# A change to a kernel

A Trainium2 kernel in Tile for eight cores. Each change is traced through the code before it is run; then its result is given, and at the end why.

## The inputs

From the reference program:

~~~python
D_MODEL = 2048
BATCH = 1
SEQ = 256
DEPTH = 1
HEAD_DIM = 128
N_HEADS = 4
BRANCH_WIDTH = N_HEADS * HEAD_DIM
N_BRANCHES = 4
DIFF_DIM = HEAD_DIM // 2
IDX_HEADS = 16
IDX_DIM = 64
TOPK_MAX = 256
DILATED_CONFIGS = ((128, 1), (512, 4), (2048, 16))
N_BUCKETS = 32
MAX_DISTANCE = 2048
BLOCK_Q = 128
RMS_EPS = 1e-6
N_BIAS_HEADS = 3 * N_HEADS
QKV_COLS = 3 * BRANCH_WIDTH
IN_SIZES = (N_BRANCHES * BRANCH_WIDTH, N_BRANCHES * D_MODEL, QKV_COLS, IDX_HEADS * IDX_DIM,
            IDX_DIM, IDX_HEADS, QKV_COLS, N_HEADS, QKV_COLS, QKV_COLS)
IN_OFFSETS = tuple(int(o) for o in np.cumsum(IN_SIZES)[:-1])
N_IN = int(sum(IN_SIZES))
kernel_name = 'hybrid_dsa_fox_diff_dilated_gated'
_drawn_inputs = setup_float32
def setup_float32(seed: int = 0) -> dict:
    key = jax.random.key(0)
    ks = jax.random.split(key, 13)
    def nrm(k, shape, scale):
        return scale * jax.random.normal(k, shape, jnp.float32)
    return {
        'x': nrm(ks[0], (BATCH, SEQ, D_MODEL), 1.0),
        'norm_w': 1.0 + nrm(ks[1], (DEPTH, D_MODEL), 0.05),
        'w_in': nrm(ks[2], (DEPTH, D_MODEL, N_IN), D_MODEL ** -0.5),
        'fox_b_f': 4.0 + nrm(ks[3], (DEPTH, N_HEADS), 1.0),
        'diff_lq1': nrm(ks[4], (DEPTH, DIFF_DIM), 0.1),
        'diff_lk1': nrm(ks[5], (DEPTH, DIFF_DIM), 0.1),
        'diff_lq2': nrm(ks[6], (DEPTH, DIFF_DIM), 0.1),
        'diff_lk2': nrm(ks[7], (DEPTH, DIFF_DIM), 0.1),
        'diff_subln_w': 1.0 + nrm(ks[8], (DEPTH, HEAD_DIM), 0.05),
        'w_branch': nrm(ks[9], (DEPTH, N_BRANCHES, BRANCH_WIDTH, D_MODEL), BRANCH_WIDTH ** -0.5),
        'w_out': nrm(ks[10], (DEPTH, D_MODEL, D_MODEL), D_MODEL ** -0.5),
        'rel_bias': nrm(ks[11], (N_BUCKETS, N_BIAS_HEADS), 0.5),
        'final_norm_w': 1.0 + nrm(ks[12], (D_MODEL,), 0.05),
    }
def setup_float32(seed=0):
    import zlib
    import numpy as np
    out = dict(_drawn_inputs(seed))
    spreads = {}
    factors = {'diff_lk1': 7.163, 'diff_lq2': 7.573, 'diff_lk2': 2.886, 'diff_subln_w': 4.313}
    for name, (base, spread) in spreads.items():
        noise = np.random.default_rng([zlib.crc32(name.encode()), seed]).standard_normal(out[name].shape)
        drawn = base * np.exp(spread * noise) if base else spread * noise
        out[name] = jnp.asarray(drawn.astype(out[name].dtype))
    for name, factor in factors.items():
        out[name] = (out[name] * factor).astype(out[name].dtype)
    return out
def setup_inputs():
    return {k: jnp.asarray(v).astype(jnp.bfloat16) for k, v in setup_float32(0).items()}
~~~

## The kernel

This version passes the check below.

~~~python
import math
from contextlib import ExitStack
import ml_dtypes
import numpy as np
import concourse.bass as bass
from concourse import mybir
from concourse.libnrt import ArmIdentity, PhysicalAddress, get_dma_mask_from_physical
from concourse.kernels.custom_comms.mesh import tile_mesh_allgather_device
BF = mybir.dt.bfloat16
F32 = mybir.dt.float32
U16 = mybir.dt.uint16
ALU = mybir.AluOpType
AF = mybir.ActivationFunctionType
AX = mybir.AxisListType
ET = mybir.EngineType
GROUPS = [list(range(8))]
NEG = -1e30
BIG = 1e30
LOW = float(ml_dtypes.bfloat16(-3e38))
KT = 16
SYNC = mybir.DependencyInfo(mybir.DependencyClass.Sync, mybir.DependencyReason.DATA)
def input_shard_spec():
    eight = ("core_a", "core_b", "hbm")
    return {
        "w_branch": (None, None, None, eight),
        "w_out": (None, None, eight),
    }
def _buckets(dist):
    dist = np.maximum(dist, 0)
    d = np.maximum(dist, 16).astype(np.float32)
    large = 16 + (np.log(d / np.float32(16)) / np.float32(math.log(2048 / 16)) * np.float32(16)).astype(np.int32)
    return np.where(dist < 16, dist, np.minimum(large, 31))
def _core_tables():
    cols = np.zeros((8, 128, 16), np.float32)
    addv = np.zeros((8, 2, 512), np.float32)
    dist = 255 - np.arange(512)
    p = np.arange(128)
    for c in range(8):
        b = c // 2
        diff = b == 2
        cols[c, :, 0] = np.where(p < 64, 1.0, 0.0 if diff else 1.0)
        cols[c, :, 1] = np.where(p < 64, 0.0, 1.0 if diff else 0.0)
        cols[c, :, 2] = -(64 ** -0.5) if diff else -(128 ** -0.5)
        cols[c, :, 3] = 0.0 if b == 0 else LOW
        cols[c, :, 4] = 0.8 if diff else 0.0
        cols[c, :, 5] = 0.0 if diff else 1.0
        cols[c, :, 6] = -1.0 if diff else 0.0
        cols[c, :, 7] = 0.0 if b == 1 else -1.0
        cols[c, :, 8] = 1.0 if b == 1 else 0.0
        cols[c, :, 9] = -0.5 if diff else 0.0
        mult = np.ones(512)
        if b == 3:
            mult = (
                (dist <= 128).astype(np.float64)
                + ((dist % 4 == 0) & (dist <= 512))
                + ((dist % 16 == 0) & (dist <= 2048))
            )
        ok = (dist >= 0) & (mult > 0)
        addv[c, :, :] = np.where(ok, -np.log(np.maximum(mult, 1)), BIG)
    onehot = (np.arange(32)[:, None] == _buckets(dist)[None, :]).astype(np.float32)
    bf = ml_dtypes.bfloat16
    hi = addv.astype(bf)
    lo = (addv - hi.astype(np.float32)).astype(bf)
    rows = np.concatenate([np.broadcast_to(onehot.astype(bf), (8, 32, 512)), hi, lo], axis=1)
    return cols, rows
def kernel(tc, ins, outs):
    nc = tc.nc
    bf = ml_dtypes.bfloat16
    tab, rows = _core_tables()
    NT = tab.shape[2]
    tab_d = nc.inline_tensor(tab.reshape(8 * 128, NT), name="core_tab")
    rows_d = nc.inline_tensor(np.ascontiguousarray(rows.reshape(8 * 36, 512)), name="bias_rows")
    pick_d = nc.inline_tensor(np.concatenate([np.eye(2), np.eye(2)]).astype(bf), name="pick")
    ii = np.arange(128)
    mats = np.concatenate(
        [np.eye(128), np.eye(128)[::-1], (ii[:, None] <= ii[None, :]).astype(np.float32), np.ones((128, 128))], axis=1)
    mats_d = nc.inline_tensor(mats.astype(bf), name="mats")
    pid = nc.partition_id()
    par = pid & 1
    b2 = pid >> 1
    why = "arithmetic on the core index"
    qkv0 = b2 * 1536 + ((b2 + 2) // 3) * 1104 + (b2 >> 1) * 4 + par * 256 + 10240
    qkv0 = nc.s_assert_within(qkv0, 10240, 16212, skip_runtime_bounds_check_because=why)
    relc = nc.s_assert_within((b2 - (b2 + 2) // 3) * 4 + par * 2, 0, 10, skip_runtime_bounds_check_because=why)
    x_d = ins["x"][0]
    w_v = ins["w_in"][0].rearrange("(kt p) n -> p kt n", p=128)
    out_d = outs[0][0]
    with ExitStack() as st:
        sb = st.enter_context(tc.tile_pool(name="sb", bufs=1))
        wk = st.enter_context(tc.tile_pool(name="wk", bufs=2))
        pp = st.enter_context(tc.tile_pool(name="pp", bufs=3, space=bass.MemoryType.PSUM))
        pl = st.enter_context(tc.tile_pool(name="pl", bufs=5, space=bass.MemoryType.PSUM))
        dr = st.enter_context(tc.tile_pool(name="dr", bufs=1, space=bass.MemoryType.DRAM))
        st.enter_context(tc.manual_schedule(engines={ET.PE, ET.Activation, ET.DVE, ET.SP}))
        def after(dma, inst):
            tc.add_manual_dep(dma.ins, inst.ins.name, SYNC, reason="pace the weight stream")
        zero = sb.tile([128, 512], BF, name="zero")
        nc.vector.memset(zero[:], 0.0)
        x_sb = sb.tile([128, 2, 2048], BF, name="x_sb", tag="xy")
        x_v = x_d.rearrange("(t p) n -> p t n", p=128)
        def load_x(eng, c):
            eng.dma_start(x_sb[:, :, c * 512:(c + 1) * 512], x_v[:, :, c * 512:(c + 1) * 512])
        nc.scalar.preload_act_table_set("natural_log_exp_and_others")
        mats = sb.tile([128, 512], BF, name="mats")
        nc.scalar.dma_start(mats[:, 0:128], mats_d[:, 0:128])
        load_x(nc.sync, 0)
        nw16 = sb.tile([16, 128], BF, name="nw16")
        nc.scalar.dma_start(nw16[:], ins["norm_w"][0].rearrange("(k p) -> k p", p=128))
        load_x(nc.scalar, 1)
        load_x(nc.scalar, 2)
        idb, flip, upp, ones = (mats[:, i * 128:(i + 1) * 128] for i in range(4))
        upones = mats[:, 256:512]
        w_q = sb.tile([128, KT, 256], BF, name="w_q", tag="wA")
        for c in range(4):
            nc.sync.dma_start(w_q[:, c * 4:c * 4 + 4, :], w_v[:, c * 4:c * 4 + 4, bass.ds(qkv0, 256)])
            if c == 0:
                load_x(nc.sync, 3)
        def load_halves(w, cols, off):
            res = []
            for h in range(2):
                res.append(nc.sync.dma_start(w[:, h * 8:(h + 1) * 8, 0:cols], w_v[:, h * 8:(h + 1) * 8, bass.ds(off, cols)]))
            return res
        w_k = sb.tile([128, KT, 256], BF, name="w_k", tag="wB")
        load_halves(w_k, 256, qkv0 + 512)
        w_m = sb.tile([128, KT, 84], BF, name="w_m")
        nc.sync.dma_start(w_m[:, :, 0:80], w_v[:, :, 12800:12880])
        nc.sync.dma_start(w_m[:, :, 80:84], w_v[:, :, 14416:14420])
        rel = sb.tile([32, 12], BF, name="rel")
        nc.gpsimd.dma_start(rel[:], ins["rel_bias"][:, :])
        ctab = sb.tile([128, NT], F32, name="ctab")
        nc.gpsimd.dma_start(ctab[:], tab_d[bass.ds(pid * 128, 128), :])
        brow = sb.tile([36, 512], BF, name="brow")
        nc.gpsimd.dma_start(brow[:], rows_d[bass.ds(pid * 36, 36), :])
        lsel = sb.tile([36, 2], BF, name="lsel")
        nc.gpsimd.dma_start(lsel[32:36, :], pick_d[:, :])
        fbb = sb.tile([128, 4], BF, name="fbb")
        nc.gpsimd.dma_start(fbb[:], ins["fox_b_f"][0:1, :].to_broadcast([128, 4]))
        subw = sb.tile([1, 128], BF, name="subw")
        nc.gpsimd.dma_start(subw[:], ins["diff_subln_w"][0:1, :])
        lamv = sb.tile([1, 4, 64], BF, name="lamv")
        for i, k in enumerate(("diff_lq1", "diff_lk1", "diff_lq2", "diff_lk2")):
            nc.gpsimd.dma_start(lamv[:, i, :], ins[k][0:1, :])
        cmask = sb.tile([128, 256], BF, name="cmask")
        nc.gpsimd.memset(cmask[:], 0.0)
        nc.gpsimd.affine_select(out=cmask[:, 128:256], in_=cmask[:, 128:256], compare_op=ALU.is_ge, fill=NEG, base=0,
                                pattern=[[-1, 128]], channel_multiplier=1)
        nc.gpsimd.tensor_scalar(cmask[:], cmask[:], ctab[:, 3:4], None, ALU.add)
        eps = sb.tile([128, 1], F32, name="eps")
        nc.vector.memset(eps[:], 1e-6)
        onef = sb.tile([128, 128], F32, name="onef")
        nc.vector.memset(onef[:], 1.0)
        oneb = sb.tile([128, 128], BF, name="oneb")
        nc.vector.memset(oneb[:], 1.0)
        wps = pp.tile([128, 512], F32, name="wps", tag="pp")
        for i in range(6):
            nc.tensor.matmul(wps[:], zero[:, 0:128], zero[:], start=True, stop=True)
        nwp = pl.tile([128, 16], BF, name="nwp", tag="pl")
        nc.tensor.transpose(nwp[:], nw16[:], idb[0:16, 0:16])
        nwT = sb.tile([128, 16], F32, name="nwT")
        nc.vector.tensor_copy(nwT[:], nwp[:])
        xT = [sb.tile([128, 256], BF, name=f"xT{k}") for k in range(KT)]
        ssq = sb.tile([128, 2, 4], F32, name="ssq")
        def mm(ps, w, c0, cn, ks):
            for k in ks:
                nc.tensor.matmul(ps, w[:, k, c0:c0 + cn], xT[k][:], start=(k == 0), stop=(k == KT - 1))
        def mmt(ps, w, t, ks):
            for k in ks:
                nc.tensor.matmul(ps, xT[k][:, t * 128:(t + 1) * 128], w[:, k, :], start=(k == 0), stop=(k == KT - 1))
        psA = [pp.tile([128, 256], F32, name=f"psA{j}", tag="pp") for j in range(2)]
        def qmm(c):
            for j in range(2):
                mm(psA[j][:], w_q, j * 128, 128, range(c * 4, c * 4 + 4))
        for c in range(4):
            ps = pl.tile([128, 4, 256], BF, name="xps", tag="pl")
            for k in range(4):
                for t in range(2):
                    kk = c * 4 + k
                    nc.tensor.transpose(ps[:, k, t * 128:(t + 1) * 128], x_sb[:, t, kk * 128:(kk + 1) * 128], idb)
            for k in range(4):
                nc.vector.tensor_scalar(xT[c * 4 + k][:], ps[:, k, :], nwT[:, c * 4 + k:c * 4 + k + 1], None, ALU.mult)
            for t in range(2):
                junk = wk.tile([128, 512], BF, name="junk", bufs=1)
                nc.scalar.activation(junk[:], x_sb[:, t, c * 512:(c + 1) * 512], AF.Square, accum_out=ssq[:, t, c:c + 1])
            if c > 1:
                qmm(c - 2)
        qmm(2)
        qmm(3)
        ssr = sb.tile([128, 2], F32, name="ssr")
        nc.vector.tensor_reduce(ssr[:], ssq[:], AX.X, ALU.add)
        rs = sb.tile([128, 2], F32, name="rs")
        nc.scalar.activation(rs[:], ssr[:], AF.Ln, bias=eps[:], scale=1.0 / 2048)
        nc.scalar.activation(rs[:], rs[:], AF.Exp, scale=-0.5)
        rh = sb.tile([128, 2, 2], BF, name="rh")
        nc.vector.tensor_copy(rh[:, 0, :], rs[:])
        nc.vector.tensor_tensor(rh[:, 1, :], rs[:], rh[:, 0, :], ALU.subtract)
        dg = sb.tile([128, 2, 2, 128], BF, name="dg")
        for h in range(2):
            nc.vector.tensor_tensor(dg[:, h, :, :], idb.unsqueeze(1).to_broadcast([128, 2, 128]),
                                    rh[:, h, :].unsqueeze(2).to_broadcast([128, 2, 128]), ALU.mult)
        rsH = sb.tile([128, 2], F32, name="rsH")
        nc.vector.tensor_scalar(rsH[:], rs[:], 0.5, None, ALU.mult)
        qT = sb.tile([128, 2, 256], BF, name="qT")
        nc.vector.tensor_scalar(lsel[0:32, :], rel[:, bass.ds(relc, 2)], ctab[0:32, 7:8], None, ALU.mult)
        prs = pl.tile([128, 2, 128], F32, name="prs", tag="pl")
        for h in range(2):
            nc.tensor.matmul(prs[:], oneb[:], dg[:, h, :, :], start=(h == 0), stop=(h == 1))
        rsb = sb.tile([128, 256], F32, name="rsb")
        nc.scalar.copy(rsb[:], prs[:].rearrange("p t f -> p (t f)"))
        for j in range(2):
            full = qT[:, j, :]
            back = bass.AP(tensor=full.tensor, offset=full.offset + 127, ap=[list(full.ap[0]), [128, 2], [-1, 128]])
            nc.vector.scalar_tensor_tensor(back, psA[j][:].rearrange("p (t f) -> p t f", t=2), ctab[:, 2:3],
                                           rsb[:].rearrange("p (t f) -> p t f", t=2), ALU.mult, ALU.mult)
        pf = pl.tile([128, 512], F32, name="pf", tag="pl")
        nc.tensor.matmul(pf[0:2, :], lsel[:], brow[:], start=True, stop=True)
        fv = sb.tile([2, 512], F32, name="fv")
        nc.scalar.copy(fv[:], pf[0:2, :])
        fd = dr.tile([2, 512], F32, name="fd")
        w_iq = sb.tile([128, KT, 128], BF, name="w_iq")
        load_halves(w_iq, 128, pid * 128 + 11776)
        nc.sync.dma_start(mats[:, 128:512], mats_d[:, 128:512])
        nc.sync.dma_start(fd[:], fv[:])
        w_z = sb.tile([128, KT, 256], BF, name="w_z")
        for k in (0, 4):
            nc.sync.dma_start(w_z[:, k:k + 4, :], w_v[:, k:k + 4, bass.ds(pid * 256, 256)])
        bst = sb.tile([128, 2, 256], F32, name="bst")
        nc.sync.dma_start(bst[:], bass.AP(tensor=fd[:].tensor, offset=fd[:].offset, ap=[[1, 128], [512, 2], [1, 256]]))
        nc.sync.dma_start(w_z[:, 8:16, :], w_v[:, 8:16, bass.ds(pid * 256, 256)])
        kr = sb.tile([128, 2, 2, 256], F32, name="kr")
        kA = sb.tile([128, 2, 256], BF, name="kA")
        kB = sb.tile([128, 2, 256], BF, name="kB")
        psk = [pp.tile([128, 256], F32, name=f"psk{j}", tag="pp") for j in range(2)]
        for j in range(2):
            mm(psk[j][:], w_k, j * 128, 128, range(0, 16))
        for kk, c in ((kB, 1), (kA, 0)):
            for j in range(2):
                nc.scalar.activation(kr[:, c, j, :], psk[j][:], AF.Copy, scale=ctab[:, c:c + 1])
                nc.gpsimd.tensor_tensor(kk[:, j, :], kr[:, c, j, :], rsb[:], ALU.mult)
        pr = sb.tile([1, 2, 64], F32, name="pr")
        nc.vector.tensor_tensor(pr[:, 0, :], lamv[:, 0, :], lamv[:, 1, :], ALU.mult)
        nc.vector.tensor_tensor(pr[:, 1, :], lamv[:, 2, :], lamv[:, 3, :], ALU.mult)
        l2 = sb.tile([1, 2], F32, name="l2")
        nc.vector.tensor_reduce(l2[:], pr[:], AX.X, ALU.add)
        nc.scalar.activation(l2[:], l2[:], AF.Exp)
        lam1 = sb.tile([1, 1], F32, name="lam1")
        nc.vector.tensor_scalar(lam1[:], l2[:, 0:1], l2[:, 1:2], 0.2, ALU.subtract, ALU.add)
        kIt = sb.tile([128, 2, 128], BF, name="kIt")
        wq = sb.tile([128, 2, 2], F32, name="wq")
        psm = [pl.tile([128, 84], F32, name=f"psm{t}", tag="pl") for t in range(2)]
        fx = sb.tile([128, 2, 4], F32, name="fx")
        for t in range(2):
            mmt(psm[t][:], w_m, t, range(16))
        for t in range(2):
            nc.scalar.activation(kIt[:, t, :].rearrange("p (c d) -> p c d", c=2),
                                 psm[t][:, 0:64].unsqueeze(1).to_broadcast([128, 2, 64]), AF.Copy, scale=rs[:, t:t + 1])
            nc.vector.tensor_copy(wq[:, t, :], psm[t][:, bass.ds(pid * 2 + 64, 2)])
            nc.vector.scalar_tensor_tensor(fx[:, t, :], psm[t][:, 80:84], rs[:, t:t + 1], fbb[:], ALU.mult, ALU.add)
        psq = pp.tile([128, 256], F32, name="psq", tag="pp")
        mm(psq[:], w_iq, 0, 128, range(0, 8))
        pkI = pl.tile([128, 256], BF, name="pkI", tag="pl")
        for t in range(2):
            nc.tensor.transpose(pkI[:, t * 128:(t + 1) * 128], kIt[:, t, :], idb)
        kI = sb.tile([128, 256], BF, name="kI")
        nc.vector.tensor_copy(kI[:], pkI[:])
        mm(psq[:], w_iq, 0, 128, range(8, 16))
        qI = sb.tile([128, 256], BF, name="qI")
        nc.scalar.copy(qI[:], psq[:])
        psz = [pp.tile([128, 256], F32, name=f"psz{t}", tag="pp") for t in range(2)]
        tz = sb.tile([128, 2, 256], F32, name="tz")
        zc = sb.tile([128, 2, 256], F32, name="zc")
        psw = pl.tile([128, 128], F32, name="psw", tag="pl")
        nc.tensor.matmul(psw[:], ones[0:1, :], subw[:], start=True, stop=True)
        plam = pl.tile([128, 2], F32, name="plam", tag="pl")
        nc.tensor.matmul(plam[:, 0:1], onef[0:1, :], lam1[:], start=True, stop=True)
        mmt(psz[0][:], w_z, 0, range(1))
        sc = []
        for j in range(2):
            pi = pl.tile([128, 384], F32, name=f"pi{j}", tag="pl")
            for t in range(2):
                n = 128 * (t + 1)
                nc.tensor.matmul(pi[:, 128 * t:128 * t + n], qI[64 * j:64 * j + 64, t * 128:(t + 1) * 128],
                                 kI[64 * j:64 * j + 64, 0:n], start=True, stop=True)
            sc.append(pi)
        r1 = sb.tile([128, 384], F32, name="r1")
        nc.scalar.activation(r1[:], sc[1][:], AF.Relu)
        t0 = sb.tile([128, 384], F32, name="t0")
        part = [sb.tile([128, 128 * (t + 1)], BF, name=f"part{t}") for t in range(2)]
        parts = [sb.tile([128, 8, 128 * (t + 1)], BF, name=f"parts{t}") for t in range(2)]
        SL = [slice(0, 128), slice(128, 384)]
        MP = "R p f -> S p R f"
        with tc.collective(replica_groups=GROUPS, shared_outs=[p_[:] for p_ in parts], sems=2) as cc:
            incs = {}
            for t in (1, 0):
                nc.vector.tensor_scalar(t0[:, SL[t]], sc[0][:, SL[t]], 0.0, wq[:, t, 0:1], ALU.max, ALU.mult)
                nc.vector.scalar_tensor_tensor(part[t][:], r1[:, SL[t]], wq[:, t, 1:2], t0[:, SL[t]], ALU.mult, ALU.add)
                incs[t] = cc.remote_dma_broadcast_einops(parts[t][:], part[t][:], remote_sem=cc.sems[t], repeat=MP)
            for t in (1, 0):
                cc.wait_inc(cc.sems[t], incs[t], acquire=[parts[t][:]])
        w_vv = sb.tile([128, KT, 256], BF, name="w_vv")
        vl = load_halves(w_vv, 256, qkv0 + 1024)
        w_g = []
        for b in range(4):
            w = sb.tile([128, KT, 256], BF, name=f"w_g{b}")
            load_halves(w, 256, pid * 256 + (2048 + 2048 * b))
            w_g.append(w)
        fa = sb.tile([128, 2, 4], F32, name="fa")
        nc.scalar.activation(fa[:], fx[:], AF.Abs)
        nc.scalar.activation(fa[:], fa[:], AF.Exp, scale=-1.0)
        nc.scalar.activation(fa[:], fa[:], AF.Ln, bias=1.0)
        fm = sb.tile([128, 2, 4], F32, name="fm")
        nc.vector.scalar_tensor_tensor(fm[:], fx[:], 0.0, fa[:], ALU.min, ALU.subtract)
        fm2 = sb.tile([128, 2, 2], F32, name="fm2")
        nc.vector.tensor_scalar(fm2[:], fm[:, :, bass.ds(par * 2, 2)], ctab[:, 8:9], None, ALU.mult)
        fh2 = sb.tile([128, 2, 2], BF, name="fh2")
        nc.vector.tensor_copy(fh2[:], fm2[:])
        fl2 = sb.tile([128, 2, 2], BF, name="fl2")
        paced = nc.vector.tensor_tensor(fl2[:], fm2[:], fh2[:], ALU.subtract)
        after(vl[0], paced)
        mmt(psz[0][:], w_z, 0, range(1, 8))
        mmt(psz[1][:], w_z, 1, range(8))
        nlam = sb.tile([128, 1], F32, name="nlam")
        nc.vector.tensor_scalar(nlam[:], plam[:, 0:1], ctab[:, 6:7], None, ALU.mult)
        subwb = sb.tile([128, 128], F32, name="subwb")
        nc.vector.tensor_scalar(subwb[:], psw[:], ctab[:, 4:5], ctab[:, 5:6], ALU.mult, ALU.add)
        epow = sb.tile([128, 4], F32, name="epow")
        nc.vector.tensor_copy(epow[:], ctab[:, 9:10].to_broadcast([128, 4]))
        lps = {}
        Pt = {}
        sm = [sb.tile([128, 2, 2], F32, name=f"sm{c}") for c in range(2)]
        def logits(j, c):
            lp = pl.tile([128, 384], F32, name=f"lp{j}{c}", tag="pl")
            kk = kA if c == 0 else kB
            for t in range(2):
                nc.tensor.matmul(lp[:, SL[t]], qT[:, j, t * 128:(t + 1) * 128], kk[:, j, 0:128 * (t + 1)], start=(t == 0),
                                 stop=(t == 1))
            lps[j, c] = lp
        def softmax(j, c):
            lp = lps[j, c]
            P = sb.tile([128, 384], F32, name=f"P{j}{c}")
            nm = sb.tile([128, 2], F32, name=f"nm{j}{c}")
            bias = bt[:, j, :]
            if c == 0:
                bm = sb.tile([128, 384], F32, name=f"bm{j}")
                nc.vector.scalar_tensor_tensor(bm[:], score[:], -LOW, bias, ALU.add, ALU.add)
                bias = bm[:]
            S = sb.tile([128, 384], F32, name=f"S{j}{c}")
            for t in range(2):
                nc.vector.tensor_tensor_reduce(out=S[:, SL[t]], in0=lp[:, SL[t]], in1=bias[:, SL[t]], scale=1.0, scalar=3e38,
                                               op0=ALU.add, op1=ALU.min, accum_out=nm[:, t:t + 1])
            for t in range(2):
                nc.scalar.activation(P[:, SL[t]], S[:, SL[t]], AF.Exp, bias=nm[:, t:t + 1], scale=-1.0, accum_out=sm[c][:, j, t:t + 1])
            Pt[j, c] = P
        rc1 = sb.tile([128, 2, 2], F32, name="rc1")
        rc0 = sb.tile([128, 2, 2], F32, name="rc0")
        s2 = sb.tile([128, 2, 2], F32, name="s2")
        f = sb.tile([128, 2, 2], F32, name="f")
        A = []
        def weigh1(j):
            nc.vector.reciprocal(rc1[:, j, :], sm[1][:, j, :])
            nc.vector.tensor_scalar(rc1[:, j, :], rc1[:, j, :], nlam[:], None, ALU.mult)
            for t in range(2):
                nc.gpsimd.tensor_scalar(Pt[j, 1][:, SL[t]], Pt[j, 1][:, SL[t]], rc1[:, j, t:t + 1], None, ALU.mult)
        def combine(j):
            nc.vector.reciprocal(rc0[:, j, :], sm[0][:, j, :])
            a = sb.tile([128, 384], BF, name=f"A{j}")
            for t in range(2):
                nc.vector.scalar_tensor_tensor(a[:, SL[t]], Pt[j, 0][:, SL[t]], rc0[:, j, t:t + 1], Pt[j, 1][:, SL[t]], ALU.mult, ALU.add)
            A.append(a)
        def zhalf(t, k0):
            mmt(psz[t][:], w_z, t, range(k0, 16))
            nc.scalar.activation(tz[:, t, :], psz[t][:], AF.Tanh, scale=rsH[:, t:t + 1])
            nc.scalar.activation(zc[:, t, :], psz[t][:], AF.Copy, scale=rsH[:, t:t + 1])
        for j in range(2):
            logits(j, 1)
        bt = sb.tile([128, 2, 384], F32, name="bt")
        cl = sb.tile([128, 2], F32, name="cl")
        for h in range(2):
            pc = pl.tile([128, 256], F32, name="pc", tag="pl")
            for t in range(2):
                for i, fb_ in enumerate((fh2, fl2)):
                    nc.tensor.matmul(pc[:, t * 128:(t + 1) * 128], fb_[:, t, h:h + 1].to_broadcast([128, 128]), upp,
                                     start=(t == 0 and i == 0), stop=(t == 1 and i == 1))
            nc.vector.tensor_copy(cl[:, h:h + 1], pc[:, 127:128])
            for blk in range(2):
                nc.vector.tensor_tensor(bt[:, h, blk * 128:(blk + 1) * 128], bst[:, h, 128 - blk * 128:256 - blk * 128], pc[:, 0:128], ALU.add)
            nc.vector.scalar_tensor_tensor(bt[:, h, 256:384], pc[:, 128:256], cl[:, h:h + 1], bst[:, h, 128:256], ALU.add, ALU.add)
        mmt(psz[0][:], w_z, 0, range(8, 12))
        psS = [pl.tile([128, 128 * (t + 1)], F32, name=f"psS{t}", tag="pl") for t in range(2)]
        for t in (1, 0):
            for r in range(8):
                nc.tensor.matmul(psS[t][:], flip, parts[t][:, r, :], start=(r == 0), stop=False)
            nc.tensor.matmul(psS[t][:], flip, cmask[:, 128 - 128 * t:256], start=False, stop=True)
        zhalf(0, 12)
        zhalf(1, 8)
        logits(0, 0)
        nc.gpsimd.tensor_tensor(zc[:].rearrange("p t (j d) -> p (t j) d", j=2), zc[:].rearrange("p t (j d) -> p (t j) d", j=2),
                                subwb[:].unsqueeze(1).to_broadcast([128, 4, 128]), ALU.mult)
        nc.gpsimd.tensor_tensor(tz[:], tz[:], zc[:], ALU.mult)
        nc.gpsimd.tensor_tensor(zc[:], zc[:], tz[:], ALU.add)
        w_br = sb.tile([128, KT, 256], BF, name="w_br", tag="wB")
        nc.sync.dma_start(w_br[:], ins["w_branch"][0].rearrange("b (k p) n -> p (b k) n", p=128))
        logits(1, 0)
        score = sb.tile([128, 384], F32, name="score")
        m8 = {}
        def peak(t, r):
            m8[t] = wk.tile([128, 8], F32, name=f"m8{t}")
            nc.vector.max(m8[t][:], score[:, SL[t]] if r else psS[t][:])
        def strike(t, r):
            nc.vector.match_replace(score[:, SL[t]], m8[t][:], score[:, SL[t]] if r else psS[t][:], LOW)
        peak(1, 0)
        strike(1, 0)
        for r in range(8):
            if r < 7:
                peak(1, r + 1)
            peak(0, r)
            if r < 7:
                strike(1, r + 1)
            strike(0, r)
            if r in (1, 2):
                softmax(r - 1, 1)
            if r in (5, 6):
                weigh1(r - 5)
        v = sb.tile([128, 2, 256], BF, name="v")
        psv = [pp.tile([128, 256], F32, name=f"psv{t}", tag="pp") for t in range(2)]
        def vevac(t):
            nc.scalar.activation(v[:, t, :], psv[t][:], AF.Copy, scale=rs[:, t:t + 1])
        for h in range(2):
            for t in range(2):
                mmt(psv[t][:], w_vv, t, range(h * 8, h * 8 + 8))
        for t in range(2):
            vevac(t)
        gt = sb.tile([128, 4, 2, 256], F32, name="gt")
        steps = [(b, t, k) for b in range(3) for h in range(2) for t in range(2) for k in range(h * 8, h * 8 + 8)]
        steps += [(3, 0, k) for k in range(KT)]
        psg = {}
        def gates(n):
            for b, t, k in steps[:n]:
                if k == 0:
                    psg[b, t] = pp.tile([128, 256], F32, name="psg", tag="pp")
                nc.tensor.matmul(psg[b, t][:], xT[k][:, t * 128:(t + 1) * 128], w_g[b][:, k, :], start=(k == 0), stop=(k == KT - 1))
                if k == KT - 1:
                    nc.scalar.activation(gt[:, b, t, :], psg[b, t][:], AF.Tanh, scale=rsH[:, t:t + 1])
            del steps[:n]
        gates(28)
        for j in range(2):
            softmax(j, 0)
        for j in range(2):
            combine(j)
        ops = [pl.tile([128, 2, 128], F32, name=f"op{j}", tag="pl") for j in range(2)]
        yb = sb.tile([128, 2, 2, 128], BF, name="yb")
        yT = [sb.tile([128, 256], BF, name=f"yT{j}") for j in range(2)]
        def transA(j):
            ap_ = pl.tile([128, 384], F32, name="aps", tag="pl")
            for i in range(3):
                nc.tensor.matmul(ap_[:, i * 128:(i + 1) * 128], A[j][:, i * 128:(i + 1) * 128], flip, start=True, stop=True)
            at = sb.tile([128, 384], BF, name=f"AT{j}")
            if j == 0:
                nc.scalar.copy(at[:], ap_[:])
            else:
                nc.vector.tensor_copy(at[:], ap_[:])
            return at
        def av(j, at):
            d0 = j * 128
            op = ops[j]
            nc.tensor.matmul(op[:, 0, :], at[:, 0:128], v[:, 0, d0:d0 + 128], start=True, stop=True)
            nc.tensor.matmul(op[:, 1, :], at[:, 128:256], v[:, 0, d0:d0 + 128], start=True, stop=False)
            nc.tensor.matmul(op[:, 1, :], at[:, 256:384], v[:, 1, d0:d0 + 128], start=False, stop=True)
            for t in range(2):
                junk2 = wk.tile([128, 128], BF, name="junk2", bufs=2)
                nc.scalar.activation(junk2[:], op[:, t, :], AF.Square, accum_out=s2[:, j, t:t + 1])
        def normed(j):
            nc.vector.tensor_scalar(s2[:, j, :], s2[:, j, :], 1.0 / 128, 1e-6, ALU.mult, ALU.add)
            nc.gpsimd.tensor_tensor(f[:, j, :], s2[:, j, :], epow[:, 0:2], ALU.pow)
        def gatedy(j):
            for t in range(2):
                nc.vector.scalar_tensor_tensor(yb[:, j, t, :], ops[j][:, t, :], f[:, j, t:t + 1], zc[:, t, j * 128:(j + 1) * 128],
                                               ALU.mult, ALU.mult)
        def outT(j):
            pt = pl.tile([128, 256], BF, name=f"ptt{j}", tag="pl")
            for t in range(2):
                nc.tensor.transpose(pt[:, t * 128:(t + 1) * 128], yb[:, j, t, :], idb)
            return (nc.vector.tensor_copy if j else nc.scalar.copy)(yT[j][:], pt[:])
        gates(30)
        at0 = transA(0)
        gates(6)
        at1 = transA(1)
        gates(2)
        av(0, at0)
        normed(0)
        gates(4)
        av(1, at1)
        normed(1)
        gatedy(0)
        gatedy(1)
        gates(8)
        yA = [sb.tile([128, 8, 256], BF, name=f"yA{j}", tag=("xy", "yA1")[j]) for j in range(2)]
        with tc.collective(replica_groups=GROUPS, shared_outs=[y_[:] for y_ in yA], sems=2) as cc:
            outT(0)
            inc0 = cc.remote_dma_broadcast_einops(yA[0][:], yT[0][:], remote_sem=cc.sems[0], repeat=MP)
            gates(7)
            y_i = outT(1)
            inc1 = cc.remote_dma_broadcast_einops(yA[1][:], yT[1][:], remote_sem=cc.sems[1], repeat=MP)
            gates(100)
            cc.wait_inc(cc.sems[0], inc0, acquire=[yA[0][:]])
            cc.wait_inc(cc.sems[1], inc1, acquire=[yA[1][:]])
        fnw = sb.tile([128, 256], BF, name="fnw")
        d = nc.sync.dma_start(
            fnw[:], ins["final_norm_w"][bass.ds(pid * 256, 256)].rearrange("(o n) -> o n", o=1).to_broadcast([128, 256]))
        after(d, y_i)
        xc = sb.tile([128, 2, 256], BF, name="xc")
        nc.sync.dma_start(xc[:], x_d[:, bass.ds(pid * 256, 256)].rearrange("(t p) n -> p t n", p=128))
        xc2 = sb.tile([128, 128], BF, name="xc2")
        nc.gpsimd.tensor_scalar(xc2[:], xc[:, 1, 128:256], 2.0, None, ALU.mult)
        w_o = sb.tile([128, KT, 256], BF, name="w_o", tag="wA")
        nc.sync.dma_start(w_o[:], ins["w_out"][0].rearrange("(k p) n -> p k n", p=128))
        mT = [sb.tile([128, 256], BF, name="mT0")] + [sb.tile([128, 128], BF, name=f"mT1{j}") for j in range(2)]
        mA = [sb.tile([128, 8, 256], BF, name="mA0")] + [sb.tile([128, 8, 128], BF, name=f"mA1{j}") for j in range(2)]
        tb = {}
        bps = {}
        pmT = {}
        def branch(t, b):
            ps = pp.tile([128, 256], F32, name="psb", tag="pp")
            for k, kk in enumerate((b * 4, b * 4 + 2, b * 4 + 1, b * 4 + 3)):
                nc.tensor.matmul(ps[:], yA[kk % 2][:, kk // 2, t * 128:(t + 1) * 128], w_br[:, kk, :], start=(k == 0), stop=(k == 3))
            bps[t, b] = ps
            tb[t, b] = wk.tile([128, 256], BF if b == 3 else F32, name="tbh" if b == 3 else "tb", bufs=2 if b == 3 else 3)
        def gated(t, b, cols=slice(0, 256)):
            nc.vector.scalar_tensor_tensor(tb[t, b][:, cols], gt[:, b, t, cols], 1.0, bps[t, b][:, cols], ALU.add, ALU.mult)
        def added(t, b):
            s = wk.tile([128, 256], BF if b == 2 else F32, name=f"sum{b}")
            nc.gpsimd.tensor_tensor(s[:], tb[t, 0 if b == 1 else "s"][:], tb[t, b][:], ALU.add)
            tb[t, "s"] = s
        def accum(t, b, js=(0, 1)):
            src = tb[t, "s" if b == 2 else 3]
            for j in js:
                if (t, j) not in pmT:
                    if t == 0:
                        both = pl.tile([128, 2, 128], F32, name="pmT", tag="pl")
                        pmT[0, 0], pmT[0, 1] = both[:, 0, :], both[:, 1, :]
                    else:
                        one = pl.tile([128, 128], F32, name=f"pmT{j}", tag="pl")
                        pmT[t, j] = one[:]
                first = b == 2 and (t == 1 or j == 0)
                last = b == 3 and (t == 1 or j == 1)
                nc.tensor.matmul(pmT[t, j], src[:, j * 128:(j + 1) * 128], idb, start=first, stop=last)
        pso = [pl.tile([128, n], F32, name=f"pso{i}", tag="pl") for i, n in enumerate((256, 128, 128))]
        def wout0(rs_):
            for r in rs_:
                for j in range(2):
                    nc.tensor.matmul(pso[0][:], mA[0][:, r, j * 128:(j + 1) * 128], w_o[:, 2 * r + j, :],
                                     start=(r == 0 and j == 0), stop=(r == 7 and j == 1))
        def wout1(j, c):
            if j == 0 and c == 1:
                nc.tensor.matmul(pso[2][:], idb, xc2[:], start=True, stop=False)
            for r in range(8):
                nc.tensor.matmul(pso[1 + c][:], mA[1 + j][:, r, :], w_o[:, 2 * r + j, c * 128:(c + 1) * 128],
                                 start=(r == 0 and j == 0 and c == 0), stop=(r == 7 and j == 1))
        for b in range(4):
            branch(0, b)
            gated(0, b)
            if b in (1, 2):
                added(0, b)
        for b in range(2):
            branch(1, b)
            gated(1, b)
        accum(0, 2)
        accum(0, 3)
        for j in range(2):
            nc.scalar.copy(mT[0][:, j * 128:(j + 1) * 128], pmT[0, j])
        ps3 = pp.tile([128, 256], F32, name="psg3", tag="pp")
        def gate3(j):
            cs = slice(j * 128, (j + 1) * 128)
            for k in range(16):
                nc.tensor.matmul(ps3[:, cs], xT[k][:, 128:256], w_g[3][:, k, cs], start=(k == 0), stop=(k == KT - 1))
            nc.scalar.activation(gt[:, 3, 1, cs], ps3[:, cs], AF.Tanh, scale=rsH[:, 1:2])
        gate3(0)
        with tc.collective(replica_groups=GROUPS, shared_outs=[m[:] for m in mA], sems=3) as cc:
            inc = cc.remote_dma_broadcast_einops(mA[0][:], mT[0][:], remote_sem=cc.sems[0], repeat=MP)
            added(1, 1)
            for b in range(2, 3):
                branch(1, b)
                gated(1, b)
                added(1, b)
            branch(1, 3)
            gated(1, 3, slice(0, 128))
            gate3(1)
            nc.scalar.preload_act_table_set("natural_log_exp_and_others")
            accum(1, 2)
            accum(1, 3, (0,))
            nc.vector.tensor_copy(mT[1][:], pmT[1, 0])
            inc1 = cc.remote_dma_broadcast_einops(mA[1][:], mT[1][:], remote_sem=cc.sems[1], repeat=MP)
            gated(1, 3, slice(128, 256))
            cc.wait_inc(cc.sems[0], inc, acquire=[mA[0][:]])
            wout0(range(0, 3))
            accum(1, 3, (1,))
            nc.vector.tensor_copy(mT[2][:], pmT[1, 1])
            inc2 = cc.remote_dma_broadcast_einops(mA[2][:], mT[2][:], remote_sem=cc.sems[2], repeat=MP)
            wout0(range(3, 8))
            cc.wait_inc(cc.sems[1], inc1, acquire=[mA[1][:]])
            wout1(0, 0)
            wout1(0, 1)
            cc.wait_inc(cc.sems[2], inc2, acquire=[mA[2][:]])
        W = [256, 128, 128]
        CS = [slice(0, 256), slice(0, 128), slice(128, 256)]
        po = [sb.tile([128, W[i] + 2], U16, name=f"po{i}") for i in range(3)]
        oA = [sb.tile([128, 8, W[i] + 2], U16, name=f"oA{i}") for i in range(3)]
        fo = [sb.tile([128, 8, 256], BF, name=f"fo{t}") for t in range(2)]
        phys_of = {a.logical: a.pa.phys for a in (ArmIdentity(k, n=128) for k in range(128))}
        r = [sb.tile([128, W[i]], F32, name=f"r{i}") for i in range(2)]
        j2 = [sb.tile([128, W[i]], BF, name=f"j2{i}") for i in range(3)]
        tot = [sb.tile([128, 1], F32, name=f"tot{i}") for i in range(3)]
        def finish(i):
            t = int(i > 0)
            s_out, y_out = po[i][:, W[i]:W[i] + 2].bitcast(F32), po[i][:, 0:W[i]].bitcast(BF)
            if i == 2:
                nc.scalar.activation(j2[i][:], pso[i][:], AF.Square, scale=0.5, accum_out=s_out)
                nc.vector.scalar_tensor_tensor(y_out, pso[i][:], 0.5, fnw[:, CS[i]], ALU.mult, ALU.mult)
                return
            nc.vector.scalar_tensor_tensor(r[i][:], pso[i][:], 0.5, xc[:, t, CS[i]], ALU.mult, ALU.add)
            nc.scalar.activation(j2[i][:], r[i][:], AF.Square, accum_out=s_out)
            nc.vector.tensor_tensor(y_out, r[i][:], fnw[:, CS[i]], ALU.mult)
        def total(i):
            nc.vector.tensor_reduce(tot[i][:], oA[i][:, :, W[i]:W[i] + 2].bitcast(F32), AX.XY, ALU.add)
        def inv(i, bias):
            nc.scalar.activation(tot[i][:], tot[i][:], AF.Ln, bias=bias, scale=1.0 / 2048)
            nc.scalar.activation(tot[i][:], tot[i][:], AF.Exp, scale=-0.5)
        def store(t, scale, n, r0, r1):
            for i in (1, 2) if t else (0,):
                o, s = fo[t][:, r0:r1, CS[i]], oA[i][:, r0:r1, 0:W[i]].bitcast(BF)
                if t and n % 2:
                    nc.scalar.activation(o, s, AF.Copy, scale=scale[:])
                else:
                    nc.vector.tensor_scalar(o, s, scale[:], None, ALU.mult)
            (nc.scalar if n % 2 else nc.sync).dma_start(out_d[t * 128:(t + 1) * 128, r0 * 256:r1 * 256],
                                                        fo[t][:, r0:r1, :].rearrange("p r f -> p (r f)"))
        wout1(1, 0)
        wout1(1, 1)
        finish(0)
        with tc.collective(replica_groups=GROUPS, shared_outs=[o_[:] for o_ in oA], sems=3) as cc:
            for arm in tc.SwitchCoreId([ET.Pool, ET.DVE, ET.Activation, ET.SP], n=128):
                rank = arm.logical % 8
                root = phys_of[arm.logical - rank]
                to = PhysicalAddress.from_phys(root, node_id=arm.node_id_4)
                inc = sum(get_dma_mask_from_physical(phys_of[arm.logical - rank + q], root).bit_count() for q in range(8))
                def send(i):
                    cc.remote_dma(oA[i][:, rank, :], po[i][:], remote_sem=cc.sems[i], pid=to.pnc, routing_id=to.rid,
                                  dma_engine_mask=get_dma_mask_from_physical(arm.pa.phys, root))
                def arrive(i):
                    cc.wait_inc(cc.sems[i], inc, acquire=[oA[i][:]])
                send(0)
                finish(1)
                send(1)
                finish(2)
                send(2)
                if rank == 0:
                    for i in range(3):
                        arrive(i)
                    total(0)
                    inv(0, eps[:])
                    store(0, tot[0], 0, 0, 4)
                    total(1)
                    nc.vector.tensor_scalar(tot[1][:], tot[1][:], 1.0 / 2048, 1e-6, ALU.mult, ALU.add)
                    total(2)
                    inv(2, tot[1][:])
                    store(0, tot[0], 1, 4, 8)
                    store(1, tot[2], 0, 0, 2)
                    store(1, tot[2], 1, 2, 4)
                    store(1, tot[2], 2, 4, 8)
~~~

## The check

Each version is built for the chip and then run in the instruction-level simulator with its race detector on. The run must end, and the outputs must be finite and agree with the reference within bounds. A version can fail by a data race, a semaphore race, a deadlock, NaN or inf, wrong values, a read of memory that it has not written, or a refusal by the build. The simulator fills memory that was never written with NaN and refuses most reads of bytes that still belong to an earlier tile. Tile gives a tile its slot at its first write; tiles of one tag take their slots in the order in which the code first writes them, while other ready work may be reordered; a deadlock over slots is found when the kernel is built.

## Change 1, to the kernel above

~~~diff
--- before.py
+++ after.py
@@ -584,7 +584,6 @@
             branch(1, 3)
             gated(1, 3, slice(0, 128))
             gate3(1)
-            nc.scalar.preload_act_table_set("natural_log_exp_and_others")
             accum(1, 2)
             accum(1, 3, (0,))
             nc.vector.tensor_copy(mT[1][:], pmT[1, 0])
@@ -613,17 +612,16 @@
             t = int(i > 0)
             s_out, y_out = po[i][:, W[i]:W[i] + 2].bitcast(F32), po[i][:, 0:W[i]].bitcast(BF)
             if i == 2:
-                nc.scalar.activation(j2[i][:], pso[i][:], AF.Square, scale=0.5, accum_out=s_out)
+                nc.scalar.activation(j2[i][:], pso[i][:], AF.Square, scale=0.5 * 2048 ** -0.5, accum_out=s_out)
                 nc.vector.scalar_tensor_tensor(y_out, pso[i][:], 0.5, fnw[:, CS[i]], ALU.mult, ALU.mult)
                 return
             nc.vector.scalar_tensor_tensor(r[i][:], pso[i][:], 0.5, xc[:, t, CS[i]], ALU.mult, ALU.add)
-            nc.scalar.activation(j2[i][:], r[i][:], AF.Square, accum_out=s_out)
+            nc.scalar.activation(j2[i][:], r[i][:], AF.Square, scale=2048 ** -0.5, accum_out=s_out)
             nc.vector.tensor_tensor(y_out, r[i][:], fnw[:, CS[i]], ALU.mult)
         def total(i):
             nc.vector.tensor_reduce(tot[i][:], oA[i][:, :, W[i]:W[i] + 2].bitcast(F32), AX.XY, ALU.add)
         def inv(i, bias):
-            nc.scalar.activation(tot[i][:], tot[i][:], AF.Ln, bias=bias, scale=1.0 / 2048)
-            nc.scalar.activation(tot[i][:], tot[i][:], AF.Exp, scale=-0.5)
+            nc.gpsimd.tensor_scalar(tot[i][:], tot[i][:], bias, -0.5, ALU.add, ALU.pow)
         def store(t, scale, n, r0, r1):
             for i in (1, 2) if t else (0,):
                 o, s = fo[t][:, r0:r1, CS[i]], oA[i][:, r0:r1, 0:W[i]].bitcast(BF)
@@ -656,10 +654,10 @@
                     for i in range(3):
                         arrive(i)
                     total(0)
-                    inv(0, eps[:])
+                    inv(0, 1e-6)
                     store(0, tot[0], 0, 0, 4)
                     total(1)
-                    nc.vector.tensor_scalar(tot[1][:], tot[1][:], 1.0 / 2048, 1e-6, ALU.mult, ALU.add)
+                    nc.vector.tensor_scalar(tot[1][:], tot[1][:], 1e-6, None, ALU.add)
                     total(2)
                     inv(2, tot[1][:])
                     store(0, tot[0], 1, 4, 8)
~~~

### Trace

1. The hunks in diff order:
   - The `preload_act_table_set` between `gate3(1)` and `accum(1, 2)` goes. It touches ScalarE's active table only.
   - `finish(2)` squares `pso[2]` with scale `0.5 * 2048 ** -0.5`. `finish(0)` and `finish(1)` square `r[i]` with `2048 ** -0.5`. The output is `s_out`, the last two U16 of `po[i]` read as one F32.
   - `inv` becomes one GpSimd `tensor_scalar` (add, then pow -0.5) in place on `tot[i]` [128,1] F32, replacing ScalarE Ln and Exp.
   - `inv(0, eps[:])` becomes `inv(0, 1e-6)`.
   - The DVE step on `tot[1]` becomes one add of 1e-6.
   - No shape, tag, PSUM tile or semaphore count changes.

2. Does anything on ScalarE still need the removed table? `gate3(1)` runs Tanh last. After it ScalarE runs Square in `finish` and Copy in `store`, while the old Ln and Exp in `inv` are gone. The Trainium skill's page on activation LUTs says that cheap functions such as copy appear in every set as filler, and that a load is put before each activation that needs one. The early Ln/Exp users (`rs`, `l2`, `fa`, the softmax) all stand before the removed line, and the first preload remains. No wait is lost with it, since it touched no tile.

3. Is the mean formed once and only once?
   - i=0: r is 0.5·pso+xc, and Square(r/√2048) summed over 256 columns gives Σr²/2048 per core. `total(0)` reduces [128,8,1] over XY, giving the mean. Then (mean+1e-6)^-0.5, as exp(-0.5·ln(sum/2048+1e-6)) gave before.
   - i=1: columns 0:128 give m1, and DVE makes m1+1e-6.
   - i=2: pso[2] was seeded with 2·xc through `xc2`, so 0.5·pso[2] is the residual sum. Its square with 0.5/√2048 gives m2.
   - `inv(2, tot[1][:])` computes (m2 + m1 + 1e-6)^-0.5. The old 1/2048 is gone from both the `inv` body and the `tot[1]` line, so no double division remains.

4. Did any producer of `s_out` stay unscaled? `finish` has two Square lines, one for i=2 and one shared by i=0 and 1. Both are edited. `y_out` still uses the unscaled r and the factor 0.5, so only the statistic moves.

5. Is the GpSimd instruction legal? `tot[i]` lies in SBUF, from `sb.tile([128, 1], F32...)`, so GpSimd's lack of PSUM access does not matter. A pointer first scalar with an immediate second one has the form of `lam1`'s `tensor_scalar(..., l2[:, 1:2], 0.2, ...)`, though that one is on DVE. GpSimd already takes a pointer scalar in `cmask` and pow in `normed`'s `tensor_tensor`. The Trainium skill does not say whether pow works as the second operation of a GpSimd `tensor_scalar`, so a small doubt remains. The pow base is at least 1e-6 in the sum, hence positive: no NaN, no inf.

6. Which engine order does the new path need?
   - arrive(0..2), DVE `total(0)`, Pool `inv(0)`, DVE `store(0,...,0,4)`, DVE `total(1)`, DVE add on `tot[1]`, DVE `total(2)`, Pool `inv(2)`, then the stores.
   - The switch lists `ET.Pool`, so Pool has this branch. Each handoff is through a tracked tile, `tot[0]`, `tot[1]` or `tot[2]`, whose read-after-write gets a semaphore.
   - Does a cycle form? `inv(0)` needs only `total(0)`. `inv(2)` needs the DVE add and `total(2)`, neither of which needs `inv(2)`. Every send stands before the `if rank == 0` block, so no arrival depends on Pool's new work.

7. Pool instructions do not order its cores against each other. Could `inv(2)` read stale bytes behind `inv(0)`? `inv(0)` writes `tot[0]` alone, while `inv(2)` reads `tot[2]` and `tot[1]`, both written by DVE. Nothing crosses cores.

8. Who reads `tot[2]`? ScalarE, in `store(1, tot[2], 1, 2, 4)`, and DVE in the others. Formerly ScalarE read its own result; now it waits on Pool for the same tile, an ordinary cross-engine edge. `oA` is read only after all three `arrive` calls. `eps` is still written and read for `rs`.

9. Weighing: the scaling is consistent in all three pieces, the table removal leaves only filler functions, and no order is lost. The riskiest new access is `inv(2)` on Pool reading `tot[1]` and `tot[2]`, closed by `total(2)` and the add line writing those tiles just ahead of it. What remains is a possible refusal of pow in that form. The forecast is a pass.

Verdict before the run: it passes the check (chance of passing: 88 in 100).

### Result

The version was refused by the build.

~~~text
AssertionError: tensor_scalar on nc.gpsimd: op0=add and op1=pow must each be one of bypass, add, subtract, mult, max, min, is_equal, is_gt, is_ge, is_le, is_lt, the Pool engine's TENSOR_SCALAR op set (neuron-cc: NCC_IXCG966 "Instruction engine check failed (Pool)"; a bit-vector op pair is a Vector-engine-only form there, NCC_IBIR766). not_equal and the bit-vector ops run on nc.vector.tensor_scalar; divide, pow, mod and abs_max on neither engine's tensor_scalar
~~~

## Trying a fix

The message refuses op1=pow on GpSimd; op0=add is in the set it prints, and it says that VectorE's tensor_scalar has no pow either. Step 5 left this form as a doubt. The line is the new body of `inv`, which change 1 added and which both `inv(0, 1e-6)` and `inv(2, tot[1][:])` reach; no other tensor_scalar uses pow. The repair has to keep the add and raise the sum to -0.5 by another instruction. `normed` already does that with a GpSimd `tensor_tensor` and ALU.pow, whose exponent is a tile. `epow` cannot serve here: it copies `ctab` column 9, which is -0.5 only where b is 2, and rank 0 has b = 0, so its exponent would be 0. A separate [128, 1] F32 tile set to -0.5 is needed, written beside `eps`.

~~~diff
--- before.py
+++ after.py
@@ -148,4 +148,6 @@
         eps = sb.tile([128, 1], F32, name="eps")
         nc.vector.memset(eps[:], 1e-6)
+        nhalf = sb.tile([128, 1], F32, name="nhalf")
+        nc.vector.memset(nhalf[:], -0.5)
         onef = sb.tile([128, 128], F32, name="onef")
         nc.vector.memset(onef[:], 1.0)
@@ -622,5 +624,6 @@
             nc.vector.tensor_reduce(tot[i][:], oA[i][:, :, W[i]:W[i] + 2].bitcast(F32), AX.XY, ALU.add)
         def inv(i, bias):
-            nc.gpsimd.tensor_scalar(tot[i][:], tot[i][:], bias, -0.5, ALU.add, ALU.pow)
+            nc.gpsimd.tensor_scalar(tot[i][:], tot[i][:], bias, None, ALU.add)
+            nc.gpsimd.tensor_tensor(tot[i][:], tot[i][:], nhalf[:], ALU.pow)
         def store(t, scale, n, r0, r1):
             for i in (1, 2) if t else (0,):
~~~

Both instructions now have forms that the passing kernel builds: a GpSimd add with a pointer or immediate scalar, and a GpSimd `tensor_tensor` pow in F32. Both cover the same 128 partitions, and `tot[i]` is tracked between them. The base is positive, so no NaN arises. The new tile takes 4 bytes per partition before padding, a small risk against the SBUF space. A second fault hidden by the refusal is possible but unlikely. Chance of passing: 91 in 100.

The patched version passed the check.

The check accepts the split: the patch cures the fault for the check, and was not run on a chip. It keeps the scaled sums and the table removal, and gives up the single fused instruction. The forecast's "add with a pointer or immediate scalar" overstates the precedent: in the passing kernel GpSimd's immediate form is `xc2`'s mult, and its add takes a pointer. The add could also stand on VectorE, as for `tot[1]`.

## Why change 1 failed

What decides is the instruction's own operation set, which the build's message states: whether pow is accepted depends on the instruction as well as the engine. Before the change `inv` formed the power on ScalarE with Ln and Exp, so the rule was never met there. Values, schedule and semaphores play no part in the refusal.

On a chip. The build refuses this version, so no program exists and nothing reaches a chip.

The trace in hindsight. Step 5 went wrong. It found the right instruction and the right question, then closed it as "a small doubt". Its precedents did not carry: `lam1` is on DVE and uses subtract and add, `cmask` on Pool uses only `ALU.add`, and `normed` takes pow through `tensor_tensor`, another instruction with its own operation set.

The printed code held a hint. `normed` needs only one exponent per core, -0.5 or 0, yet the kernel copies `ctab[:, 9:10]` into a [128, 4] tile `epow` so that the pow can run as a `tensor_tensor`. No `tensor_scalar` in the passing kernel uses pow on any engine. That per-core exponent would otherwise suit a pointer scalar, so its absence was worth weighing; the hint does not prove the rule.

Step 9 then named the read of `tot[1]` and `tot[2]` as the riskiest new access, left the refusal of pow as a mere remainder, and forecast a pass. The scaling in steps 3 and 4 holds, and the patched version leaves it untouched.

To carry over. When a change moves arithmetic into a `tensor_scalar`, on GpSimd or VectorE, check each of its operations against the set that this instruction has on that engine; pow accepted in a GpSimd `tensor_tensor` does not show that `tensor_scalar` takes it, and by the message neither engine's does.
